# A change to a kernel

A Trainium2 kernel in raw Bass. Each change is traced through the code before it is run; then its result is given, and at the end why.

## The inputs

From the reference program:

~~~python
D_MODEL = 1024
BATCH = 1
SEQ = 256
DEPTH = 1
SSD_INNER = D_MODEL
SSD_HEAD_DIM = 64
SSD_HEADS = SSD_INNER // SSD_HEAD_DIM
SSD_GROUPS = 4
SSD_STATE = 128
SSD_CHUNK = 128
SSD_CONV = 4
SSD_BC = SSD_GROUPS * SSD_STATE
SSD_CONV_CH = SSD_INNER + 2 * SSD_BC
DT_MIN = 0.001
DT_MAX = 0.1
ATT_HEAD_DIM = 64
ATT_HEADS = D_MODEL // 128
ATT_INNER = ATT_HEADS * ATT_HEAD_DIM
Q_BLOCK = 128
N_GROUPS = 4
EXPERTS_PER_GROUP = 4
N_EXPERTS = N_GROUPS * EXPERTS_PER_GROUP
TOP_K = 2
EXPERT_FF = D_MODEL // 2
IN_SIZES = (SSD_INNER, SSD_CONV_CH, SSD_HEADS, ATT_INNER, ATT_INNER, ATT_INNER, ATT_HEADS, D_MODEL, D_MODEL)
N_IN = sum(IN_SIZES)
N_MOD = 6
DEEPNORM_ALPHA = (2 * DEPTH) ** 0.25
DEEPNORM_BETA = (8 * DEPTH) ** -0.25
LN_EPS = 1e-5
DEPTH_2 = 2
HEAD_DIM = 64
ROPE_THETA = 10000.0
NORM_EPS = 1e-6
QUERY_BLOCK = 128
N_MEM = 256
SWA_HEADS = 8
SWA_KV_HEADS = 2
SWA_WINDOW = 128
NSA_HEADS = 8
NSA_KV_GROUPS = 2
NSA_CMP_BLOCK = 32
NSA_CMP_STRIDE = 16
NSA_SEL_BLOCK = 64
def setup_inputs(seed=0):
    out = dict(first_inputs(seed))
    for name, value in second_inputs(seed + 1).items():
        if name != "x":
            out[name + "_2"] = value
    return out
def setup_inputs(seed=0):
    import zlib
    import numpy as np
    out = dict(_drawn_inputs(seed))
    spreads = {}
    factors = {'b_mod': 3.553,
     'conv_b': 5.441,
     'd_skip': 3.688,
     'ssd_norm_w': 4.55,
     'b_router_group': 6.046,
     'b_router_expert': 8.0,
     'swa_sinks_2': 3.651,
     'nsa_pe_k_2': 8.0,
     'mla_q_norm_2': 3.851,
     'norm_xattn_2': 3.464}
    for name, (base, spread) in spreads.items():
        noise = np.random.default_rng([zlib.crc32(name.encode()), seed]).standard_normal(out[name].shape)
        drawn = base * np.exp(spread * noise) if base else spread * noise
        out[name] = jnp.asarray(drawn.astype(out[name].dtype))
    for name, factor in factors.items():
        out[name] = (out[name] * factor).astype(out[name].dtype)
    return out
~~~

## The kernel

This version passes the check below. Parts that the changes do not touch are left out, as marked.

~~~python
from contextlib import ExitStack
import numpy as np
import concourse.bass as bass
from concourse import mybir
F32 = mybir.dt.float32
F32R = mybir.dt.float32r
I32 = mybir.dt.int32
ALU = mybir.AluOpType
ACT = mybir.ActivationFunctionType
AX_X = mybir.AxisListType.X
P = 128
SEQ = 256
TB = SEQ // P
D = 1024
KD = D // P
HALF = 512
# ... lines 17 to 19 left out
SSD_HEADS, SSD_P, SSD_GROUPS, SSD_N = 16, 64, 4, 128
SSD_R = SSD_HEADS // SSD_GROUPS
CONV_TILES = (D + 2 * SSD_GROUPS * SSD_N) // P
CONV_K = 4
FOX_HEADS = 8
# ... lines 25 to 35 left out
LAYERS = 2
HEADS, HD = 8, 64
# ... lines 38 to 40 left out
MLA_Q, MLA_KV, MLA_QK, MLA_ROPE = 384, 256, 96, 32
XH, XD = 4, 128
# ... lines 43 to 48 left out
IN_ORDERS = ([1, 0, 2, 3, 4, 5], [0, 1, 2, 4, 3, 5])
PAIRED = (0, 2)
SLOTS = 3
SLOT = KD * HALF
# ... lines 53 to 55 left out
    def __init__(self, ap, full, free, given=0):
        self.ap, self.full, self.free, self.given = ap, full, free, given
        self.start, self.per, self.uses, self.total = {}, {}, {}, given
    def begin(self, part, per_round):
        self.part, self.start[part], self.per[part], self.uses[part] = part, self.total, per_round, {}
# ... lines 61 to 69 left out
    def nth(self, part, name, rnd=0):
        return self.start[part] + rnd * self.per[part] + self.uses[part][rnd if part == "layer" else 0].index(name) + 1
class Steps:
    def __init__(self, eng, sem):
        self.eng, self.sem, self.base, self.n, self.rnd, self.per = eng, sem, 0, 0, 0, 0
    def begin(self, rnd, per):
        self.n, self.rnd, self.per = 0, rnd, per
    def done(self, ins):
        ins.then_inc(self.sem, 1)
        self.n += 1
    def settle(self):
        self.eng.wait_ge(self.sem, self.base + self.rnd * self.per + self.n)
# ... lines 82 to 85 left out
class Named:
    def __init__(self, sem, **parts):
        self.sem, self.parts, self.start, total = sem, {}, {}, 0
        for part, (rounds, names) in parts.items():
            self.parts[part], self.start[part] = names, total
            total += rounds * len(names[0] if isinstance(names, tuple) else names)
        self.total = total
    def at(self, part, name, rnd=0):
        names = self.parts[part]
        if isinstance(names, tuple):
# ... lines 96 to 104 stand in the diff
LAYER_CHUNKS = ([f"in{i}" for i in IN_ORDERS[0]] + ["g0", "qb", "kvb", "g1", "g2", "cmp", "g3", "g4", "g5"]
                + ["bra", "brb", "brc", "memk", "out0", "out1", "memv", "xq", "xo"]
                + [f"gu{i}" for i in range(KFF // 2)] + [f"fd{i}" for i in range(6)])
FOX_STEPS = [("fox", pp, qb) for pp in range(2) for qb in range(TB)]
# ... lines 109 to 116 left out
FILLERS = {("fox", 0, 0): ("gs0", 0), ("fox", 0, 1): ("gs0", 1)}
# ... lines 118 to 121 left out
    done = sum(GATE_PARTS_AT[:n])
# ... lines 123 to 125 left out
FIRST_SPLIT = [f"xbc{i}" for i in range(4)] + ["q", "k", "v", "z0", "z1", "ga0", "ga1"]
SPLIT = ["bra", "brb", "brc", "memk", "out0", "out1", "memv", "xq", "xo"] + [f"gu{i}" for i in range(KFF // 2)] + [f"fd{i}" for i in range(6)]
SPLITS = ([f"in{i}" for i in IN_ORDERS[0]] + ["g0a", "g0"] + SPLIT[:-1] + ["next in0", "fd5"], [f"in{i}" for i in IN_ORDERS[1][1:]] + ["g0a", "g0"] + SPLIT)
# ... lines 129 to 149 left out
def place_chunks():
    place, at, landed = {}, 0, [0] * SLOTS
    for part, (rounds, names) in PARTS.items():
# ... lines 153 to 160 left out
        landed = [a + rounds * b for a, b in zip(landed, per)]
        at += rounds * len(names)
    return place
PLACE = place_chunks()
# ... lines 165 to 169 left out
def two_blocks(nc, t, out):
    with ExitStack() as ctx, nc.allow_non_contiguous_dma(reason="small vectors turned onto partitions"):
        def sb(name, shape, dt=F32):
            return ctx.enter_context(nc.sbuf_tensor(name, shape, dt))
        def sem(name):
            return ctx.enter_context(nc.semaphore(name))
        ring_at = -(-nc.sbuf_base // 32) * 32
        ring = sb("ring", [P, SLOTS, SLOT])
        x_rows = sb("x_rows", [P, TB, D])
        h_rows_at = -(-nc.sbuf_base // 32) * 32
        h_rows = sb("h_rows", [P, TB, D])
        h_t_at = -(-nc.sbuf_base // 32) * 32
        h_t = sb("h_t", [P, KD, SEQ])
        ident = sb("ident", [P, P])
        tri = sb("tri", [P, SEQ])
# ... lines 185 to 195 left out
        stage = sb("stage", [P, P])
        c_col = sb("c_col", [P, KD])
        c_act = sb("c_act", [P, KD])
        conv_col = sb("conv_col", [P, CONV_TILES * (CONV_K + 1) + KD])
        bias24 = sb("bias24", [P, SSD_HEADS + FOX_HEADS])
        a_log_b = sb("a_log_b", [P, SSD_HEADS])
        d_skip_b = sb("d_skip_b", [P, SSD_HEADS])
        sp = sb("sp", [P, 6, TB, SSD_HEADS + FOX_HEADS])
# ... lines 204 to 233 left out
        strip_head = sb("strip_head", [P, 1])
        arena_at = -(-nc.sbuf_base // 32) * 32
        arena = sb("arena", [P, ARENA])
        ring_r = nc.alloc_sbuf_tensor_at("ring_r", [P, SLOTS, SLOT], F32R, offset=ring_at)
        first_low = nc.alloc_sbuf_tensor_at("first_low", [P, KD, SEQ], F32R, offset=h_rows_at)
# ... lines 239 to 249 left out
        at = 0
        mod = view(at, 6, D)
        xs = view(at, TB, SSD_HEADS, SSD_P)
        at += 6 * D
        b_mod = view(at, 1, 2 * D)
# ... lines 255 to 272 left out
        BIAS_ROW = P - (len(MOD_CHUNKS) - len(MOD_FIRST)) * (HALF // P)
# ... lines 274 to 300 left out
        at = 0
# ... lines 302 to 340 left out
        at = S_AT + 3072
# ... lines 342 to 362 left out
        first_high = view_r("first_high", 6 * D + CONV_TILES * SEQ, KD, SEQ)
# ... lines 364 to 368 left out
        o_low = {"a": view_r("oa_low", LAT_AT - 1024, KF, SEQ), "b": view_r("ob_low", SLOT, KF, SEQ), "c": view_r("oc_low", ROT_AT, KF, SEQ)}
# ... lines 370 to 376 left out
            return Bank(ap, sem(f"{name}_full"), sem(f"{name}_free"))
        G0, G1 = bank("g0", 0, 1), bank("g1", 1, 1)
        S, PT = bank("s", 2, 2), bank("p", 4, 2)
# ... lines 380 to 386 stand in the diff
            if i in MOD_SUMMED and i != 4:
                return (S, PT)[MOD_SUMMED.index(i) % 2]
            if i in (4, 5):
                return G[5 - i]
            if i < len(MOD_FIRST):
                return (S, G0, PT, G1)[i]
            return G[i % 2]
# ... lines 394 to 397 left out
        def mod_cols(i):
            return mod[:, i // 2, i % 2 * HALF:(i % 2 + 1) * HALF]
        def banks_of(part, tag):
            return (S, PT) if part == "layer" and tag in ASIDE else G
# ... lines 402 to 404 left out
        landed = [sem(f"landed{s}") for s in range(SLOTS)]
        in_x, in_small, in_ln, in_stage, in_route = (sem(n) for n in ("in_x", "in_small", "in_ln", "in_stage", "in_route"))
        in_c, in_vec = sem("in_c"), sem("in_vec")
        consts = sem("consts")
# ... lines 409 to 411 left out
        conv_done, conv_tanhed = sem("conv_done"), sem("conv_tanhed")
        angle_ready, sines_ready = sem("angle_ready"), sem("sines_ready")
        sums_exp, forget_ready = sem("sums_exp"), sem("forget_ready")
# ... lines 415 to 424 stand in the diff
        expert_landed = [sem(f"expert_landed_{name}") for name in PAIR_CHUNKS]
        pick_ready, pick_g_ready = sem("pick_ready"), sem("pick_g_ready")
        expert_tanhed = sem("expert_tanhed")
        z_tanhed = sem("z_tanhed")
        norms = ["mix", "qn", "kvn", "mem", "xattn", "ffn"]
        x_ready = Named(sem("x_ready"), mid=(1, ["x0", "x1"]), layer=(LAYERS, ["ffn0", "ffn1"]))
# ... lines 431 to 433 left out
        squares = Named(sem("squares"), first=(1, ["gy0", "gy1"]), layer=(LAYERS, norms), last=(1, ["out0", "out1"]))
        var_ready = Named(sem("var_ready"), first=(1, ["h", "gy0", "gy1", "ln1_0", "h2_0", "ln1_1", "h2_1"]), mid=(1, ["ln2"]), layer=(LAYERS, norms), last=(1, ["out0", "out1"]))
        rstd_ready = Named(sem("rstd_ready"), first=(1, ["h", "gy0", "gy1", "ln1_0", "h2_0", "ln1_1", "h2_1"]), mid=(1, ["ln2"]), layer=(LAYERS, norms), last=(1, ["out0", "out1"]))
        gy_ready = sem("gy_ready")
        rows = Named(sem("rows_ready"), first=(1, ["h_left", "h_right", "gy0", "gy1", "mg0", "mg1", "h2_0", "h2_1"]),
                     layer=(LAYERS, ["swa", "nsa", "twice", "lat", "mk", "blk", "hcv", "mla_v", "ob", "mem", "merged", "xattn"]))
        masked = Named(sem("scores_masked"), first=(1, [step_tag(s) for s in FOX_STEPS]), layer=(LAYERS, [step_tag(s) for s in LAYER_STEPS]))
        probs = Named(sem("probs_ready"), first=(1, [step_tag(s) for s in FOX_STEPS]), layer=(LAYERS, [step_tag(s) for s in LAYER_STEPS]))
# ... lines 442 to 447 left out
        used = {}
        def chunk(eng, part, name, rnd=0):
            slot, count, per = PLACE[part, name]
            eng.wait_ge(landed[slot], count + rnd * per)
            return ring[:, slot, :]
        def high_of(name, rnd):
            return high_w[(name, rnd) if (name, rnd) in high_w else name]
# ... lines 455 to 458 left out
        def keys(w, k, n):
            return w[:, 0:k * n].rearrange("p (k n) -> p k n", n=n)
        block = ctx.enter_context(nc.Block())
        @block.tensor
        def _(pe):
            def claim(b, name, rnd=0):
                v = b.turn(name, rnd)
                if not (isinstance(v, int) and v == 0):
                    pe.wait_ge(b.free, v)
# ... lines 468 to 488 left out
            def weights(part, name, k, n, rnd=0):
                if name in (SPLITS[0] if part == "layer" else FIRST_SPLIT):
                    return split_chunk(name, k, n, rnd, part)
                return keys(chunk(pe, part, name, rnd), k, n)
            def split_chunk(name, k, n, rnd, part="layer"):
                pe.wait_ge(low_ready.sem, low_ready.at(part, *in_round(name, rnd)))
# ... lines 495 to 497 left out
            def product_rows(part, name, tag, lhs, w, nk, lo, n, rnd=0, last=True, blocks=range(TB), midway=None):
                for tb in blocks:
                    b = banks_of(part, tag)[tb]
                    claim(b, tag, rnd)
                    both = passes(lhs, w)
                    for k in range(nk):
                        if midway is not None and tb == blocks[0] and k == nk // 2:
                            midway()
                        for i, (x, a) in enumerate(both):
                            ins = pe.matmul(b.ap[:, 0:n], x[:, k, tb * P:(tb + 1) * P], a[:, k, lo:lo + n],
                                            start=k == 0 and i == 0, stop=k == nk - 1 and i == len(both) - 1)
                    ins.then_inc(b.full, 1)
                if last:
                    used[part, name] = (b, tag)
            def product_turned(part, name, tag, rhs, w, nk, rnd=0, midway=None, second_half=None):
                for f in range(4):
                    b = G[f // 2]
                    if f == 2 and second_half is not None:
                        second_half()
                    if f % 2 == 0:
                        claim(b, tag, rnd)
                    for k in range(nk):
                        if midway is not None and f == 0 and k == nk // 2:
                            midway()
                        both = passes(w, rhs)
                        for i, (a, x) in enumerate(both):
                            ins = pe.matmul(b.ap[:, (f % 2) * SEQ:(f % 2 + 1) * SEQ], a[:, k, f * P:(f + 1) * P], x[:, k, :],
                                            start=k == 0 and i == 0, stop=k == nk - 1 and i == len(both) - 1)
                    if f % 2:
                        ins.then_inc(b.full, 1)
                used[part, name] = (G1, tag)
# ... lines 529 to 553 left out
            def turn_probs(part, step, rnd=0):
# ... lines 555 to 562 left out
                ins.then_inc(PT.full, 1)
            def output_step(part, step, v, rnd=0, width=HD):
                tag, kbs = step_tag(step), keys_of(step) // P
                claim(O, tag, rnd)
                pe.wait_ge(PT.free, PT.nth(part, tag, rnd))
# ... lines 568 to 585 left out
            pe.wait_ge(consts, 1)
            pe.wait_ge(c_ready, 1)
            def modulation(i):
                name, b = MOD_CHUNKS[i], mod_bank(i)
                if i in MOD_SUMMED:
                    pe.wait_ge(mod_parts, MOD_SUMMED.index(i) + 1)
                    claim(b, name)
                    pe.matmul(b.ap[:, 0:HALF], tri[:, P:SEQ], mod_cols(i), start=True, stop=False)
                    used["first", name] = (mod_parts, lambda rnd: MOD_SUMMED.index(i) + 1)
                else:
                    w = keys(chunk(pe, "first", name), KD, HALF)
                    claim(b, name)
                    for k in range(KD):
                        pe.matmul(b.ap[:, 0:HALF], c_act[:, k:k + 1].broadcast_to([P, P]), w[:, k, :], start=k == 0, stop=False)
# ... lines 600 to 632 stand in the diff
                    for i in range(4):
                        ins = pe.transpose(b.ap[:, i * P:(i + 1) * P], piece(4 * j + i), ident[:, :])
                    ins.then_inc(b.full, 1)
            def block_turned(tag, tb):
                for j, b in enumerate((X, O)):
                    pe.wait_ge(b.free, b.nth("first", f"{tag}{tb}{j}"))
            def product_block(name, tb, x):
                b = G[int(name[-1])]
                claim(b, f"{name}b{tb}")
                w = keys(chunk(pe, "first", name), KD, HALF)
# ... lines 643 to 645 left out
                used["first", name] = (b, f"{name}b{tb}")
            pe.wait_ge(in_stage, 16 * 4)
            claim(X, "conv_col")
            n = CONV_TILES * (CONV_K + 1) + KD
            pe.transpose(X.ap[:, 0:n], stage[0:n, :], ident[0:n, 0:n]).then_inc(X.full, 1)
# ... lines 651 to 672 stand in the diff
                    product_turned("first", name, name, x, w, KD)
            modulation(8)
            def gate_half(name, tb):
                product_rows("first", name, name, h_t, keys(chunk(pe, "first", name), KD, HALF), KD, 0, HALF, last=tb == 1, blocks=(tb,))
            for b in G:
# ... lines 678 to 684 left out
            product_wide("first", "att", fox_ot)
# ... lines 686 to 688 left out
            pe.matmul(X.ap[:, 32:64], tri[:, P:SEQ], a_in, start=True, stop=True).then_inc(X.full, 1)
# ... lines 690 to 727 left out
            def inside(c):
# ... lines 729 to 735 left out
                ins.then_inc(PT.full, 1)
# ... lines 737 to 744 left out
            def gy_block(tb):
                pe.wait_ge(rows.sem, rows.at("first", f"gy{tb}"))
                turn_block("gy", tb, lambda k: ssd_y[:, tb, k * P:(k + 1) * P])
            def mg_block(tb):
                pe.wait_ge(rows.sem, rows.at("first", f"mg{tb}"))
# ... lines 750 to 771 left out
            for tb in range(TB):
                pe.wait_ge(rows.sem, rows.at("first", f"h2_{tb}"))
# ... lines 774 to 876 left out
                    pe.wait_ge(x_ready.sem, x_ready.at("layer", f"ffn{r // 2}", l - 1))
# ... lines 878 to 884 left out
            for l in range(LAYERS):
# ... lines 886 to 912 left out
                pe.wait_ge(low_ready.sem, low_ready.at("layer", "g0a", l))
                w = keys(high_of("g0", l), KD, HALF), keys(ring_r[:, PLACE["layer", "g0"][0], :], KD, HALF)
                product_rows("layer", "g0", "g0", (mix_high, mix_low), w, KD, 0, HALF, l,
                             midway=lambda: pe.wait_ge(low_ready.sem, low_ready.at("layer", "g0", l)))
                pe.wait_ge(rows.sem, rows.at("layer", "lat", l))
# ... lines 918 to 928 left out
                pe.wait_ge(rows.sem, rows.at("layer", "twice", l))
                turn_rows("nsc", [pair(kc_twice, 0, i) for i in range(4)], l)
                pe.wait_ge(rows.sem, rows.at("layer", "swa", l))
# ... lines 932 to 967 left out
                    pe.wait_ge(probs.sem, probs.at("layer", step_tag(step), l))
# ... lines 969 to 983 left out
                pe.wait_ge(rows.sem, rows.at("layer", "nsa", l))
# ... lines 985 to 996 left out
                        pe.wait_ge(rows.sem, rows.at("layer", "mla_v", l))
# ... lines 998 to 1005 left out
                        pe.wait_ge(rows.sem, rows.at("layer", "blk", l))
# ... lines 1007 to 1013 left out
                        pe.wait_ge(rows.sem, rows.at("layer", "hcv", l))
# ... lines 1015 to 1024 left out
                        pe.wait_ge(rows.sem, rows.at("layer", "ob", l))
# ... lines 1026 to 1037 left out
                pe.wait_ge(rows.sem, rows.at("layer", "mem", l))
# ... lines 1039 to 1046 left out
                    pe.wait_ge(rows.sem, rows.at("layer", "merged", l))
# ... lines 1048 to 1051 left out
                product_rows("layer", "out0", "out0", (mg_high, h_low), split_chunk("out0", KD, HALF, l), KD, 0, HALF, l,
                             midway=lambda: turned("layer", "mg", 4, l))
# ... lines 1054 to 1056 left out
                pe.wait_ge(rows.sem, rows.at("layer", "xattn", l))
# ... lines 1058 to 1094 left out
                pe.wait_ge(rstd_ready.sem, rstd_ready.at("layer", "ffn", l))
# ... lines 1096 to 1136 left out
        def _(sync):
            last = [None] * SLOTS
            def sources(part, name, rnd):
                def cols(w, lo, n):
# ... lines 1141 to 1169 left out
            def load(part, name, rnd=0):
                slot, before = PLACE[part, name][0], last[PLACE[part, name][0]]
# ... lines 1172 to 1201 left out
            def load_pair(p, q, first=False):
                for j, name in enumerate(PAIR_CHUNKS):
                    where, count = done_with[name]
# ... lines 1205 to 1219 left out
            for s in range(SLOTS):
                where, count = done_with[PAIR_CHUNKS[s]]
# ... lines 1222 to 1233 left out
        def _(pool):
# ... lines 1235 to 1264 left out
            pool.sem_inc(consts, 1)
# ... lines 1266 to 1271 left out
            pool.sem_inc(consts, 1)
# ... lines 1273 to 1280 left out
                pool.wait_ge(var_ready.sem, var_ready.at("first", name))
# ... lines 1282 to 1290 left out
        def _(act):
            st = Steps(act, act_steps)
            act.wait_ge(in_c, 16)
            act.activation(c_act[:, :], c_col[:, :], ACT.Tanh, scale=0.5).then_inc(c_tanh, 1)
            act.dma_start(stage[0:64, :], t["conv_w"][0].rearrange("j (t p) -> (j t) p", p=P)).then_inc(in_stage, 16)
            act.dma_start(stage[64:80, :], t["conv_b"][0].rearrange("(t p) -> t p", p=P)).then_inc(in_stage, 16)
            act.dma_start(stage[80:88, :], t["ssd_norm_w"][0].rearrange("(t p) -> t p", p=P)).then_inc(in_stage, 16)
            act.dma_start(stage[BIAS_ROW:, :], t["b_mod"][0, 2 * D:].rearrange("(t p) -> t p", p=P)).then_inc(in_stage, 16)
            act.dma_start(b_mod[0:1, :, :].rearrange("p a n -> p (a n)"), t["b_mod"][:, 0:2 * D]).then_inc(in_small, 16)
            act.dma_start(x_rows[:, :, :], t["x"][0].rearrange("(b p) n -> p b n", p=P)).then_inc(in_x, 16)
            for dst, src in ((bias24[:, 0:SSD_HEADS], "dt_bias"), (bias24[:, SSD_HEADS:], "forget_b"), (a_log_b[:, :], "a_log"),
                             (d_skip_b[:, :], "d_skip"), (route_b[:, 0:N_GROUPS], "b_router_group"), (route_b[:, N_GROUPS:], "b_router_expert")):
                act.dma_start(dst, t[src].broadcast_to([P, dst.shape[1]])).then_inc(in_vec, 16)
            act.dma_start(pos_i[:, :], t["positions_2"].rearrange("a (b p) -> p (a b)", p=P)).then_inc(in_vec, 16)
            def copy_turned(part, tag, n, dst, rnd=0, size=P):
                for r in range(n):
# ... lines 1307 to 1309 left out
                    act.activation(d, b.ap[0:size, 0:d.shape[1] * SEQ].rearrange("p (k n) -> p k n", n=SEQ), ACT.Copy).then_inc(b.free, 1)
            def take(part, name, dst, func=ACT.Copy, scale=1.0, rnd=0, only=range(2)):
                for i in only:
# ... lines 1313 to 1320 left out
                    act.activation(d, src, func, scale=scale if isinstance(scale, float) else scale[:, i:i + 1]).then_inc(b.free, 1)
# ... lines 1322 to 1324 left out
            def make_high(name, rnd, *free, part="layer"):
                slot, count, per = PLACE[part, name]
                act.wait_ge(landed[slot], count + rnd * per)
                for where, value in free:
                    act.wait_ge(where, value)
                n = chunk_size(name)
                act.activation(high_of(name, rnd)[:, 0:n], ring[:, slot, 0:n], ACT.Copy).then_inc(high_ready.sem, 1)
# ... lines 1332 to 1352 left out
            def attention(part, steps, rnd=0, filler=None, between={}):
                exp_step(part, steps[0], rnd)
                for n, step in enumerate(steps):
# ... lines 1356 to 1360 left out
                    act.wait_ge(PT.full, PT.nth(part, step_tag(step), rnd))
                    act.activation(probs_t[:, 0:nh, 0:kb, :], PT.ap[:, :].rearrange("p (i b n) -> p i b n", i=4, b=2)[:, 0:nh, 0:kb, :], ACT.Copy)\
                        .then_inc(PT.free, 1)
                    if n in between:
                        between[n]()
            def keep_strips(i):
# ... lines 1367 to 1383 stand in the diff
                act.activation(conv_tanh[:, 4 * c:4 * c + 4, :], conv[:, 4 * c:4 * c + 4, :], ACT.Tanh).then_inc(conv_tanhed, 1)
            act.wait_ge(sp_abs, 1)
            act.activation(a_log_b[:, :], a_log_b[:, :], ACT.Exp)
            act.activation(sp[:, 1], sp[:, 1], ACT.Exp, scale=-1.0).then_inc(sp_exp, 1)
            act.wait_ge(sp_one, 1)
            act.activation(sp[:, 3], sp[:, 2], ACT.Ln).then_inc(sp_ln, 1)
            def take_first(name, *how):
                take("first", name, *how)
                if FIRST_SPLIT.index(name) + 2 < len(FIRST_SPLIT):
                    make_high(FIRST_SPLIT[FIRST_SPLIT.index(name) + 2], 0, part="first")
            for i in range(4):
                take_first(f"xbc{i}", lambda j, i=i: xbc_pad[:, 4 * i + 2 * j:4 * i + 2 * j + 2, CONV_K - 1:])
# ... lines 1396 to 1401 left out
            for i in range(2):
                for tb, b in enumerate(G):
                    act.wait_ge(b.full, b.nth("first", f"z{i}"))
                    act.activation(z_silu[:, tb, i * HALF:(i + 1) * HALF], b.ap[:, :], ACT.Tanh, scale=0.5).then_inc(z_tanhed, 1)
# ... lines 1406 to 1410 left out
            def take_gate_half(name, tb):
                b, i = G[tb], int(name[2:])
                act.wait_ge(b.full, b.nth("first", name))
                act.activation(gate_ssd[:, tb, i * HALF:(i + 1) * HALF], b.ap[:, :], ACT.Tanh, scale=0.5).then_inc(b.free, 1)
# ... lines 1415 to 1423 left out
            act.activation(b_rows[:, :, :], O.ap[:, :].rearrange("p (g n) -> p g n", n=SSD_N), ACT.Copy).then_inc(O.free, 1)
# ... lines 1425 to 1429 left out
            act.activation(states[:, :, :], S.ap[:, :].rearrange("p (g n) -> p g n", n=SSD_R * SSD_P), ACT.Copy).then_inc(S.free, 1)
# ... lines 1431 to 1441 left out
            for i, name in enumerate(["ln1_g", "ln1_b", "ln2_g", "ln2_b"]):
                act.dma_start(ln_rows[:, i, :], t[name].broadcast_to([P, D])).then_inc(in_ln, 16)
# ... lines 1444 to 1446 left out
            for i in (6, 7):
                b = mod_bank(i)
                act.wait_ge(b.full, b.nth("first", MOD_CHUNKS[i]))
                act.activation(by_pair(mod_cols(i)), in_pairs(b.ap[:, :]), ACT.Copy).then_inc(b.free, 1)
# ... lines 1451 to 1456 left out
            def layer_vectors(l):
                for lo, name, n in ((G_MIX, "norm_mix_2", KD), (G_XATTN, "norm_xattn_2", KD), (G_MEM, "norm_mem_2", KD), (G_FFN, "norm_ffn_2", KD),
                                    (G_QN, "mla_q_norm_2", 3), (G_KVN, "mla_kv_norm_2", 2)):
                    act.dma_start(stage[lo:lo + n, :], t[name][l].rearrange("(t p) -> t p", p=P)).then_inc(in_layer, 16)
                for lo, name in ((G_PEK, "nsa_pe_k_2"), (G_PEV, "nsa_pe_v_2")):
                    act.dma_start(stage[lo:lo + 16, :], t[name][l].rearrange("(j a) d -> j (a d)", a=2)).then_inc(in_layer, 16)
                act.dma_start(sink_neg[:, :], t["swa_sinks_2"][l].rearrange("(a n) -> a n", a=1).broadcast_to([P, HEADS])).then_inc(in_layer, 16)
# ... lines 1464 to 1466 left out
            def take_tokens(at_q):
                for j, b in enumerate((MO, MX)):
                    act.wait_ge(b.full, at_q)
                    act.activation(taken_t[:, 4 * j:4 * j + 4, :], b.ap[:, :].rearrange("p (k n) -> p k n", n=P), ACT.Copy).then_inc(b.free, 1)
# ... lines 1471 to 1473 left out
            with act.Fori(0, n_pairs) as q:
                act.wait_ge(M0.full, M0.nth("moe", "gate", q))
                act.activation(expert_t[:, 0, :], M0.ap[:, :], ACT.Tanh, scale=0.5).then_inc(expert_tanhed, 1)
                act.wait_ge(M1.full, M1.nth("moe", "turned", q))
                act.activation(pick_t[:, 0, :], M1.ap[:, 0:SEQ], ACT.Copy).then_inc(M1.free, 1)
                take_tokens(MO.nth("moe", "taken", q))
            for l in range(LAYERS):
                def done(tag):
                    b = banks_of("layer", tag)[1]
                    return b.full, b.nth("layer", tag, l)
# ... lines 1484 to 1492 left out
                    act.wait_ge(x_ready.sem, x_ready.at("layer", "ffn1", l - 1))
# ... lines 1494 to 1497 left out
                act.wait_ge(rstd_ready.sem, rstd_ready.at("layer", "mix", l))
                def make_first_gate_high(free):
                    slot, count, per = PLACE["layer", "g0"]
# ... lines 1501 to 1505 left out
                def take_in(i):
                    if i in PAIRED:
                        take("layer", f"in{i}", lambda tb: proj[:, tb, IN_AT[i]:IN_AT[i + 1]].rearrange("p (r f d) -> p f r d", f=2, d=HD),
                             scale=mix_scale[:, 0, :], rnd=l)
# ... lines 1510 to 1520 left out
                act.wait_ge(var_ready.sem, var_ready.at("layer", "qn", l))
# ... lines 1522 to 1537 left out
                def make_gate_high(name, q):
                    slot, count, per = PLACE["layer", name]
# ... lines 1540 to 1548 left out
                act.wait_ge(rows.sem, rows.at("layer", "swa", l))
# ... lines 1550 to 1564 left out
                    act.wait_ge(masked.sem, masked.at("layer", step_tag(step), l))
# ... lines 1566 to 1591 left out
                        act.wait_ge(rows.sem, rows.at("layer", "mla_v", l))
# ... lines 1593 to 1651 left out
                act.wait_ge(x_ready.sem, x_ready.at("layer", f"ffn{tb}", LAYERS - 1))
                act.activation(h_rows[:, tb, :], x_rows[:, tb, :], ACT.Square, accum_out=square_sum[:, tb:tb + 1]).then_inc(squares.sem, 1)
        @block.vector
        def _(dve):
# ... lines 1656 to 1658 left out
            def across(v, n):
                return v.unsqueeze(1).broadcast_to([v.shape[0], n, v.shape[1]])
# ... lines 1661 to 1670 left out
                        dve.wait_ge(x_high.sem, x_high.at("layer", f"{tag}{k // 2}", rnd))
# ... lines 1672 to 1679 left out
            def make_low(name, part="layer", rnd=0):
                n, slot = chunk_size(name), PLACE[part, name][0]
                dve.wait_ge(high_ready.sem, high_ready.at(part, *in_round(name, rnd)))
                dve.tensor_tensor(ring_r[:, slot, 0:n], ring[:, slot, 0:n], high_of(name, rnd)[:, 0:n].bitcast(F32), ALU.subtract).then_inc(low_ready.sem, 1)
# ... lines 1684 to 1704 left out
            def scale_shift(v, scale, shift):
                st.done(dve.tensor_tensor(v, v, across(scale, TB), ALU.mult))
                st.settle()
                return dve.tensor_tensor(v, v, across(shift, TB), ALU.add)
            def mask_step(part, step, rnd=0):
# ... lines 1710 to 1712 left out
                scale = {"mla": MLA_QK, "x": XD}.get(kind, HD) ** -0.5
# ... lines 1714 to 1785 left out
            dve.tensor_scalar(c_act[:, :], c_act[:, :], 0.5, None, ALU.mult).then_inc(c_ready, 1)
            def add_modulation(i):
                slot, count, _ = PLACE["first", MOD_CHUNKS[i]]
                w, total = keys(ring[:, slot, :], KD, HALF), mod_cols(i)
                dve.wait_ge(landed[slot], count)
                for k in range(KD):
                    if k == 0:
                        ins = dve.tensor_scalar(total, w[:, k, :], c_act[:, k:k + 1], None, ALU.mult)
                    else:
                        ins = dve.scalar_tensor_tensor(total, w[:, k, :], c_act[:, k:k + 1], total, ALU.mult, ALU.add)
                    if k < KD - 1:
                        st.done(ins)
                        st.settle()
                ins.then_inc(mod_parts, 1)
# ... lines 1800 to 1811 stand in the diff
            dve.tensor_copy(conv_col[:, nc_:], X.ap[:, nc_:nc_ + KD]).then_inc(X.free, 1)
            dve.wait_ge(in_x, 16)
# ... lines 1814 to 1835 stand in the diff
            dve.wait_ge(sp_exp, 1)
            dve.tensor_scalar(sp[:, 2], sp[:, 1], 1.0, None, ALU.add).then_inc(sp_one, 1)
            dve.wait_ge(sp_one, 1)
            st.done(dve.tensor_scalar(sp[:, 4], sp[:, 2], -1.0, None, ALU.add))
            st.settle()
            st.done(dve.tensor_scalar(sp[:, 5], sp[:, 4], 0.0, None, ALU.is_equal))
            st.settle()
            st.done(dve.tensor_tensor(sp[:, 4], sp[:, 4], sp[:, 5], ALU.add))
            st.settle()
            st.done(dve.reciprocal(sp[:, 4], sp[:, 4]))
            st.done(dve.tensor_tensor(sp[:, 5], sp[:, 5], sp[:, 1], ALU.mult))
            st.settle()
            st.done(dve.tensor_tensor(sp[:, 4], sp[:, 4], sp[:, 1], ALU.mult))
            st.settle()
            dve.wait_ge(sp_ln, 1)
            st.done(dve.tensor_tensor(sp[:, 3], sp[:, 3], sp[:, 4], ALU.mult))
            st.settle()
            st.done(dve.tensor_tensor(sp[:, 3], sp[:, 3], sp[:, 5], ALU.add))
            st.settle()
            st.done(dve.scalar_tensor_tensor(sp[:, 5], sp[:, 0], 0.0, sp[:, 3], ALU.max, ALU.add))
            st.settle()
            st.done(dve.tensor_copy(dt_a[:, 0], sp[:, 5, :, 0:SSD_HEADS]))
# ... lines 1858 to 1864 stand in the diff
                for j in range(CONV_K):
                    for tile in range(4 * c, 4 * c + 4):
                        tap = xbc_pad[:, tile, j:j + SEQ]
                        w = conv_col[:, j * CONV_TILES + tile:j * CONV_TILES + tile + 1]
# ... lines 1869 to 1903 left out
            dve.wait_ge(consts, 1)
# ... lines 1905 to 1939 left out
            for half in range(2):
                for tb, b in enumerate(G):
                    d = gate_att[:, tb, half * HALF:(half + 1) * HALF]
                    dve.wait_ge(b.full, b.nth("first", f"att{half}"))
# ... lines 1944 to 1947 left out
            dve.tensor_tensor(dt_a[:, 4], X.ap[:, 32:64].rearrange("p (t h) -> p t h", t=TB), dt_a[:, 2], ALU.subtract).then_inc(X.free, 1)
# ... lines 1949 to 1979 left out
                dve.wait_ge(squares.sem, squares.at("first", f"gy{tb}"))
                dve.tensor_scalar(var_in[:, one_tb], square_sum[:, one_tb], 1.0 / D, LN_EPS, ALU.mult, ALU.add).then_inc(var_ready.sem, 1)
                dve.wait_ge(rstd_ready.sem, rstd_ready.at("first", f"gy{tb}"))
# ... lines 1983 to 2012 left out
            for tb in range(TB):
                for i, b in enumerate(G):
                    cols = half_of(i)
# ... lines 2016 to 2029 left out
            def joined(tb, i):
                b, cols = G[i], half_of(i)
# ... lines 2032 to 2034 left out
            def summed(tb, i):
                cols = half_of(i)
# ... lines 2037 to 2043 left out
                dve.wait_ge(rstd_ready.sem, rstd_ready.at("first", f"ln1_{tb}"))
# ... lines 2045 to 2053 left out
                dve.wait_ge(rstd_ready.sem, rstd_ready.at("first", f"h2_{tb}"))
# ... lines 2055 to 2173 left out
            with dve.Fori(0, n_pairs) as q:
# ... lines 2175 to 2185 left out
                for half, b in enumerate((MO, MX)):
                    cols = slice(half * HALF, (half + 1) * HALF)
# ... lines 2188 to 2203 left out
            def gained(half):
                cols = slice(half * HALF, (half + 1) * HALF)
# ... lines 2206 to 2211 left out
            def scaled(half):
                cols = slice(half * HALF, (half + 1) * HALF)
# ... lines 2214 to 2231 left out
            for l in range(LAYERS):
                if l:
                    mix_low_half(l, 1)
                dve.wait_ge(squares.sem, squares.at("layer", "mix", l))
                dve.tensor_scalar(var_in[:, :], square_sum[:, :], 1.0 / D, RMS_EPS, ALU.mult, ALU.add).then_inc(var_ready.sem, 1)
                dve.wait_ge(rstd_ready.sem, rstd_ready.at("layer", "mix", l))
# ... lines 2238 to 2270 left out
                dve.wait_ge(rows.sem, rows.at("layer", "swa", l))
# ... lines 2272 to 2278 left out
                for half, name in enumerate(("g0a", "g0")):
                    slot, part = PLACE["layer", "g0"][0], slice(half * SLOT // 2, (half + 1) * SLOT // 2)
                    dve.wait_ge(high_ready.sem, high_ready.at("layer", name, l))
                    dve.tensor_tensor(ring_r[:, slot, part], ring[:, slot, part], high_of("g0", l)[:, part].bitcast(F32), ALU.subtract).then_inc(low_ready.sem, 1)
                st.done(rms_rows("layer", "qn", MLA_Q, RMS_EPS, lambda tb: proj[:, tb, C_QA:C_KV], lambda tb: lat[:, tb, 0:MLA_Q], l))
                rms_rows("layer", "kvn", MLA_KV, RMS_EPS, lambda tb: proj[:, tb, C_KV:C_KR], lambda tb: lat[:, tb, MLA_Q:], l).then_inc(rows.sem, 1)
# ... lines 2285 to 2291 left out
                dve.wait_ge(rows.sem, rows.at("layer", "nsa", l))
# ... lines 2293 to 2305 left out
                def make_blocks():
# ... lines 2307 to 2309 left out
                    for v in range(2):
                        for half in range(2):
                            lanes = slice(HD * half, HD * half + HD)
# ... lines 2313 to 2349 left out
                    dve.wait_ge(probs.sem, probs.at("layer", step_tag(step), l))
# ... lines 2351 to 2438 left out
                        rms_rows("layer", "mem", D, RMS_EPS, lambda tb: mem_rows[:, tb, :], lambda tb: mem_rows[:, tb, :], l).then_inc(rows.sem, 1)
# ... lines 2440 to 2454 left out
                rms_rows("layer", "xattn", D, RMS_EPS, lambda tb: x_rows[:, tb, :], lambda tb: h_rows[:, tb, :], l).then_inc(rows.sem, 1)
# ... lines 2456 to 2470 left out
                dve.wait_ge(squares.sem, squares.at("layer", "ffn", l))
                dve.tensor_scalar(var_in[:, :], square_sum[:, :], 1.0 / D, RMS_EPS, ALU.mult, ALU.add).then_inc(var_ready.sem, 1)
                dve.wait_ge(rstd_ready.sem, rstd_ready.at("layer", "ffn", l))
# ... lines 2474 to 2563 left out
~~~

## The check

Each version is built for the chip and then run in the instruction-level simulator with its race detector on. The run must end, and the outputs must be finite and agree with the reference within bounds. A version can fail by a data race, a semaphore race, a deadlock, NaN or inf, wrong values, a read of memory that it has not written, or a refusal by the build. The simulator fills memory that was never written with NaN and refuses most reads of bytes that still belong to an earlier tile.

## Change 1, to the kernel above

~~~diff
--- before.py
+++ after.py
@@ -96,9 +96,9 @@
             return self.start[part] + rnd * len(names[0]) + names[rnd].index(name) + 1
         return self.start[part] + rnd * len(names) + names.index(name) + 1
 MOD_CHUNKS = [f"mod{i}" for i in range(6 * D // HALF)]
-MOD_FIRST = [MOD_CHUNKS[i] for i in (0, 2, 1, 3)]
+MOD_FIRST = [MOD_CHUNKS[i] for i in (2, 0, 3, 1)]
 MOD_SUMMED = [8, 9, 10, 11, 4]
-FIRST_CHUNKS = (MOD_FIRST + ["dtf"] + [f"xbc{i}" for i in range(4)] + ["q", "k", "v", "z0", "z1", "ga0", "ga1", "mod8", "gs0", "mod9", "mod10", "att",
+FIRST_CHUNKS = (MOD_FIRST + ["xbc0", "dtf"] + [f"xbc{i}" for i in range(1, 4)] + ["q", "k", "v", "z0", "z1", "ga0", "ga1", "mod8", "gs0", "mod9", "mod10", "att",
                 "mod11", "gs1", "mod4", "mod5", "so0", "so1", "o0", "o1", "mod6", "mod7"])
 PAIR_CHUNKS = ["gate0", "gate1", "up0", "up1", "down0", "down1"]
 GATE_CHUNKS = [f"g{i}" for i in range(6)]
@@ -380,7 +380,7 @@
         O, X = bank("o", 6, 1), bank("x", 7, 1)
         G, BANKS = (G0, G1), {"G0": G0, "G1": G1, "S": S, "P": PT, "O": O, "X": X}
         ASIDE = ("in1", "bra1", "brb1", "brc1", "out1", "memv", "xo1")
-        MOD_ORDER = range(len(MOD_FIRST))
+        dt_lanes, group_sel = mod[:, 4, 0:SEQ], mod[:, 5, 0:24]
         def mod_bank(i):
             if i in (9, 10):
                 return G[i - 9]
@@ -415,10 +415,10 @@
         seg_exp, seg_cut, decay_ready = sem("seg_exp"), sem("seg_cut"), sem("decay_ready")
         conv_ready, xdt_ready = sem("conv_ready"), sem("xdt_ready")
         route_in, route_out = sem("route_in"), sem("route_out")
-        high_ready = Named(sem("high_ready"), first=(1, FIRST_SPLIT), layer=(LAYERS, SPLITS))
-        low_ready = Named(sem("low_ready"), first=(1, FIRST_SPLIT), layer=(LAYERS, SPLITS))
+        high_ready = Named(sem("high_ready"), first=(1, ["xbc0a"] + FIRST_SPLIT), layer=(LAYERS, SPLITS))
+        low_ready = Named(sem("low_ready"), first=(1, ["xbc0a"] + FIRST_SPLIT), layer=(LAYERS, SPLITS))
         x_high = Named(sem("x_high"), layer=(LAYERS, SPLIT_X))
-        first_low_ready = sem("first_low_ready")
+        first_low_ready, dt_lanes_ready = sem("first_low_ready"), sem("dt_lanes_ready")
         ff_high_ready, ff_low_ready = sem("ff_high_ready"), sem("ff_low_ready")
         gate_tanhed, ff_used = sem("gate_tanhed"), sem("ff_used")
         picked_ready, rounds_ready, sums_cleared, alpha_ready = sem("picked_ready"), sem("rounds_ready"), sem("sums_cleared"), sem("alpha_ready")
@@ -600,33 +600,36 @@
                     used["first", name] = (b, name)
                 modulation_end(i)
             def modulation_end(i):
-                name, b = MOD_CHUNKS[i], mod_bank(i)
-                if i == MOD_ORDER[0]:
-                    pe.wait_ge(in_small, 16)
-                    pe.wait_ge(in_stage, 16 * 4)
-                if i < len(MOD_FIRST):
-                    ins = pe.matmul(b.ap[:, 0:HALF], tri[0:1, P:SEQ], b_mod[0:1, 0, i * HALF:(i + 1) * HALF], start=False, stop=True)
-                else:
-                    for j in range(HALF // P):
-                        row = BIAS_ROW + (i - len(MOD_FIRST)) * (HALF // P) + j
-                        ins = pe.matmul(b.ap[:, j * P:(j + 1) * P], ident[BIAS_ROW:, row:row + 1].broadcast_to([P - BIAS_ROW, P]), stage[BIAS_ROW:, :],
-                                        start=False, stop=j == HALF // P - 1)
+                b = mod_bank(i)
+                for j in range(HALF // P):
+                    row = BIAS_ROW + (i - len(MOD_FIRST)) * (HALF // P) + j
+                    ins = pe.matmul(b.ap[:, j * P:(j + 1) * P], ident[BIAS_ROW:, row:row + 1].broadcast_to([P - BIAS_ROW, P]), stage[BIAS_ROW:, :],
+                                    start=False, stop=j == HALF // P - 1)
                 ins.then_inc(b.full, 1)
             def mod_strips(i):
                 name, b = MOD_CHUNKS[i], mod_bank(i)
+                biased = i < len(MOD_FIRST)
+                claim(b, f"{name}s")
+                if biased:
+                    pe.wait_ge(in_small, 16)
+                    pe.matmul(b.ap[0:32, 0:HALF], tri[0:1, P:P + 32], b_mod[0:1, 0, i * HALF:(i + 1) * HALF], start=True, stop=False)
                 w = keys(chunk(pe, "first", name), KD, HALF)
-                claim(b, f"{name}s")
                 for k in range(KD):
                     lanes = slice(32 * (k % 4), 32 * (k % 4) + 32)
-                    ins = pe.matmul(b.ap[lanes, 0:HALF], c_act[:, k:k + 1].broadcast_to([P, 32]), w[:, k, :], start=k < 4, stop=k >= 4)
+                    ins = pe.matmul(b.ap[lanes, 0:HALF], c_act[:, k:k + 1].broadcast_to([P, 32]), w[:, k, :],
+                                    start=k < 4 and not (biased and k == 0), stop=k >= 4)
                 ins.then_inc(b.full, 1)
                 used["first", name] = (b, f"{name}s")
             def strips_sum(i):
                 b = mod_bank(i)
                 claim(b, MOD_CHUNKS[i])
                 pe.wait_ge(consts, 2)
-                pe.matmul(b.ap[:, 0:HALF], strip_head[:, 0:1].broadcast_to([P, P]), mod_cols(i), start=True, stop=False)
-                modulation_end(i)
+                summed = i < len(MOD_FIRST)
+                ins = pe.matmul(b.ap[:, 0:HALF], strip_head[:, 0:1].broadcast_to([P, P]), mod_cols(i), start=True, stop=summed)
+                if summed:
+                    ins.then_inc(b.full, 1)
+                else:
+                    modulation_end(i)
             def turn_block(tag, tb, piece):
                 for j, b in enumerate((X, O)):
                     claim(b, f"{tag}{tb}{j}")
@@ -651,22 +654,39 @@
             def h_half(half):
                 pe.wait_ge(rows.sem, rows.at("first", ("h_left", "h_right")[half]))
                 turn_rows("h", [lambda tb, k=k: h_rows[:, tb, k * P:(k + 1) * P] for k in range(4 * half + 4)], first=2 * half)
+            mod_strips(2)
             mod_strips(0)
-            mod_strips(2)
+            strips_sum(2)
+            mod_strips(3)
             strips_sum(0)
-            strips_sum(2)
             mod_strips(1)
+            strips_sum(3)
             h_half(0)
             strips_sum(1)
-            mod_strips(3)
-            strips_sum(3)
             h_half(1)
             turned("first", "h", 4)
             w = chunk(pe, "first", "dtf")[:, 0:KD * 24].rearrange("p (k n) -> p k n", n=24)
-            product_rows("first", "dtf", "dtf", h_t, w, KD, 0, 24)
+            claim(S, "dtfs")
+            for k in range(KD):
+                ins = pe.matmul(S.ap[32 * (k % 4):32 * (k % 4) + 24, 0:SEQ], w[:, k, :], h_t[:, k, :], start=k < 4, stop=k >= 4)
+            ins.then_inc(S.full, 1)
+            used["first", "dtf"] = (S, "dtfs")
+            def lanes_sum():
+                pe.wait_ge(dt_lanes_ready, 1)
+                claim(PT, "dtf")
+                for tb in range(TB):
+                    ins = pe.matmul(PT.ap[:, tb * HALF:tb * HALF + 24], dt_lanes[:, tb * P:(tb + 1) * P], group_sel, start=True, stop=True)
+                ins.then_inc(PT.full, 1)
+            def right_half():
+                pe.wait_ge(first_low_ready, 2)
+                pe.wait_ge(low_ready.sem, low_ready.at("first", "xbc0"))
+            x = first_high, first_low
             pe.wait_ge(first_low_ready, 1)
-            for name in FIRST_SPLIT:
-                w, x = weights("first", name, KD, HALF), (first_high, first_low)
+            pe.wait_ge(low_ready.sem, low_ready.at("first", "xbc0a"))
+            w = keys(high_of("xbc0", 0), KD, HALF), keys(ring_r[:, PLACE["first", "xbc0"][0], :], KD, HALF)
+            product_turned("first", "xbc0", "xbc0", x, w, KD, midway=right_half, second_half=lanes_sum)
+            for name in FIRST_SPLIT[1:]:
+                w = weights("first", name, KD, HALF)
                 if name in ("v", "z0", "z1", "ga0", "ga1"):
                     product_rows("first", name, name, x, w, KD, 0, HALF)
                 else:
@@ -1367,17 +1387,22 @@
                 b = mod_bank(i)
                 act.wait_ge(b.full, b.nth("first", f"{MOD_CHUNKS[i]}s"))
                 act.activation(mod_cols(i), b.ap[:, 0:HALF], ACT.Copy).then_inc(b.free, 1)
-            for i in (0, 2, 1):
+            def make_first_high(half):
+                slot, count, _ = PLACE["first", "xbc0"]
+                part = slice(half * SLOT // 2, (half + 1) * SLOT // 2)
+                act.wait_ge(landed[slot], count)
+                act.activation(high_of("xbc0", 0)[:, part], ring[:, slot, part], ACT.Copy).then_inc(high_ready.sem, 1)
+            for i in (2, 0, 3, 1):
                 keep_strips(i)
             for r in range(4):
                 if r == 2:
-                    keep_strips(3)
-                    make_high("xbc0", 0, part="first")
+                    make_first_high(0)
                 b = (X, O)[r % 2]
                 act.wait_ge(b.full, b.nth("first", f"h{r}"))
                 for dst in (h_t, first_high):
                     ins = act.activation(dst[:, 2 * r:2 * r + 2, :], b.ap[:, :].rearrange("p (k n) -> p k n", n=SEQ), ACT.Copy)
                 ins.then_inc(b.free, 1)
+            make_first_high(1)
             make_high("xbc1", 0, (rows.sem, rows.at("first", "h_right")), part="first")
             def conv_gate(c):
                 act.wait_ge(conv_done, c + 1)
@@ -1800,12 +1825,19 @@
             def take_modulation(i):
                 b = mod_bank(i)
                 dve.wait_ge(b.full, b.nth("first", MOD_CHUNKS[i]))
-                plus = 0.0 if i // 2 in (0, 3) else 1.0
+                plus = 0.0 if i // 2 == 3 else 1.0
                 dst, src = mod_cols(i), b.ap[:, 0:HALF]
                 if i // 2 == 4:
                     dst, src = by_pair(dst), in_pairs(src)
                 dve.tensor_scalar(dst, src, plus, None, ALU.add).then_inc(b.free, 1)
             dve.wait_ge(c_ready, 1)
+            dve.wait_ge(consts, 1)
+            st.done(dve.memset(dt_lanes, 0.0))
+            st.done(dve.tensor_copy(group_sel, ident[:, 0:24]))
+            for g in range(1, 4):
+                st.settle()
+                st.done(dve.tensor_tensor(group_sel, group_sel, ident[:, 32 * g:32 * g + 24], ALU.add))
+            st.settle()
             dve.wait_ge(X.full, X.nth("first", "conv_col"))
             nc_ = CONV_TILES * (CONV_K + 1)
             st.done(dve.tensor_scalar(conv_col[:, 0:nc_], X.ap[:, 0:nc_], 0.5, None, ALU.mult))
@@ -1814,22 +1846,40 @@
             layer_norm("first", "h", x_rows, h_rows)
             layer_norm_end("first", "h", x_rows, h_rows)
             for half, name in enumerate(("h_left", "h_right")):
-                cols = slice(half * HALF, (half + 1) * HALF)
-                for i in (half, 2 + half):
-                    take_modulation(i)
-                for i in (half, 2 + half):
-                    dve.wait_ge(mod_bank(i).free, mod_bank(i).nth("first", MOD_CHUNKS[i]))
-                scale_shift(h_rows[:, :, cols], mod[:, 1, cols], mod[:, 0, cols]).then_inc(rows.sem, 1)
-            make_low("xbc0", "first")
+                v = h_rows[:, :, half * HALF:(half + 1) * HALF]
+                scale, shift = MOD_CHUNKS[2 + half], MOD_CHUNKS[half]
+                b, b_shift = mod_bank(2 + half), mod_bank(half)
+                dve.wait_ge(b.full, b.nth("first", scale))
+                dve.scalar_tensor_tensor(v, across(b.ap[:, 0:HALF], TB), 1.0, v, ALU.add, ALU.mult).then_inc(b.free, 1)
+                dve.wait_ge(b.free, b.nth("first", scale))
+                dve.wait_ge(b_shift.full, b_shift.nth("first", shift))
+                dve.tensor_tensor(v, v, across(b_shift.ap[:, 0:HALF], TB), ALU.add).then_inc(rows.sem, 1)
+                dve.wait_ge(rows.sem, rows.at("first", name))
+                dve.sem_inc(b_shift.free, 1)
             for b, r in ((X, 2), (O, 3)):
-                dve.wait_ge(b.free, b.nth("first", f"h{r}"))
-            dve.tensor_tensor(first_low[:, :, :], h_t[:, :, :], first_high[:, :, :].bitcast(F32), ALU.subtract).then_inc(first_low_ready, 1)
+                dve.wait_ge(b.full, b.nth("first", f"h{r}"))
+            for half, name in enumerate(("xbc0a", "xbc0")):
+                for b, r in ((X, 2 * half), (O, 2 * half + 1)):
+                    dve.wait_ge(b.free, b.nth("first", f"h{r}"))
+                tiles = slice(half * KD // 2, (half + 1) * KD // 2)
+                dve.tensor_tensor(first_low[:, tiles, :], h_t[:, tiles, :], first_high[:, tiles, :].bitcast(F32), ALU.subtract).then_inc(first_low_ready, 1)
+                slot, part = PLACE["first", "xbc0"][0], slice(half * SLOT // 2, (half + 1) * SLOT // 2)
+                dve.wait_ge(high_ready.sem, high_ready.at("first", name))
+                dve.tensor_tensor(ring_r[:, slot, part], ring[:, slot, part], high_of("xbc0", 0)[:, part].bitcast(F32), ALU.subtract).then_inc(low_ready.sem, 1)
+            dve.wait_ge(S.full, S.nth("first", "dtfs"))
+            for g in range(4):
+                lanes = slice(32 * g, 32 * g + 24)
+                st.done(dve.tensor_copy(dt_lanes[lanes, :], S.ap[lanes, 0:SEQ]))
+            st.settle()
+            dve.sem_inc(S.free, 1)
+            dve.sem_inc(dt_lanes_ready, 1)
+            make_low("xbc1", "first")
             dve.wait_ge(in_vec, 16 * 7)
-            for tb, b in enumerate(G):
-                dve.wait_ge(b.full, b.nth("first", "dtf"))
-                dve.tensor_tensor(sp[:, 0, tb, :], b.ap[:, 0:24], bias24[:, :], ALU.add).then_inc(b.free, 1)
-            for b in G:
-                dve.wait_ge(b.free, b.nth("first", "dtf"))
+            dve.wait_ge(PT.full, PT.nth("first", "dtf"))
+            st.done(dve.tensor_tensor(sp[:, 0, 0, :], PT.ap[:, 0:24], bias24[:, :], ALU.add))
+            dve.tensor_tensor(sp[:, 0, 1, :], PT.ap[:, HALF:HALF + 24], bias24[:, :], ALU.add).then_inc(PT.free, 1)
+            st.settle()
+            dve.wait_ge(PT.free, PT.nth("first", "dtf"))
             st.done(dve.tensor_scalar(sp[:, 0, :, SSD_HEADS:], sp[:, 0, :, SSD_HEADS:], -1.0, None, ALU.mult))
             st.settle()
             dve.scalar_tensor_tensor(sp[:, 1], sp[:, 0], -1.0, sp[:, 0], ALU.mult, ALU.max).then_inc(sp_abs, 1)
@@ -1858,7 +1908,6 @@
             st.done(dve.tensor_scalar(sp[:, 5, :, SSD_HEADS:], sp[:, 5, :, SSD_HEADS:], HD ** 0.5, None, ALU.mult))
             st.settle()
             dve.scalar_tensor_tensor(dt_a[:, 1], dt_a[:, 0], -1.0, across(a_log_b[:, :], TB), ALU.mult, ALU.mult).then_inc(forget_ready, 1)
-            make_low("xbc1", "first")
             def convolve(c):
                 for b in G:
                     dve.wait_ge(b.free, b.nth("first", f"xbc{c}"))
~~~

### Trace

1. Hunks in order.
- `MOD_FIRST` becomes mod2, mod0, mod3, mod1; `FIRST_CHUNKS` puts `xbc0` before `dtf`: ring order.
- `MOD_ORDER` goes; `dt_lanes = mod[:, 4, 0:SEQ]` and `group_sel = mod[:, 5, 0:24]` alias the arena's `mod`.
- `high_ready` and `low_ready` gain "xbc0a"; new semaphore `dt_lanes_ready`.
- `modulation_end` keeps only the stage rows; `mod_strips` puts the bias first in strip 0; `strips_sum` closes its own group.
- PE order is 2,0,3,1; dtf becomes 24-lane strips in S, then `lanes_sum` into PT; xbc0 is split in halves.
- ACT: `make_first_high(0)` and `(1)`, strips in order 2,0,3,1.
- DVE: `dt_lanes` and `group_sel` setup, fused modulation from PSUM, halved lows, lane copies, `make_low("xbc1")` moved up.

2. Banks. `mod_bank` for i<4 is (S, G0, PT, G1)[i]: mod0 S, mod1 G0, mod2 PT, mod3 G1. The DVE takes `mod_bank(2 + half)` as scale: PT, then G1; shift: S, then G0. The old code used `mod[:, 1]` (chunks 2, 3) as scale and `mod[:, 0]` as shift, and the indices agree.

3. Is the bias still added once? In `mod_strips`, `tri[0:1, P:P + 32]` against `b_mod[0:1, 0, i * HALF:...]` writes partitions 0-31 with `start=True`. Then k=0 runs with `start=False`, so it adds in quadrant 0; k=1..3 start their own quadrants, and k=4..7 accumulate. `start` clears only the bank × quadrant written, per the Trainium skill's PSUM page, so strips 1-3 leave the bias alone. `strip_head` then sums one row per strip (its fill is in left-out pool lines), so the bias enters once. `b_mod` is `view(at, 1, 2 * D)`; its row 0 spans 2048 columns, and i up to 3 reads 1536:2048. The `tri` row is the all-ones block's first row, as the removed bias line also used. `in_small` at 16 is waited before the read.

4. Does that early bias matmul need `consts`? `pe.wait_ge(consts, 1)` heads the PE program, and `tri` was used under the same wait. The removed `in_stage` wait in `modulation_end` is covered by `pe.wait_ge(in_stage, 16 * 4)` ahead of the conv_col transpose, before any `modulation_end`. That closes.

5. Aliasing of `mod`: rows 4 and 5 are 4096..6143 of the arena. `mod[:, 4]` is chunks 8, 9 and `mod[:, 5]` chunks 10, 11. `add_modulation(8)` writes `mod_cols(8)` = `mod[:, 4, 0:HALF]`, over `dt_lanes`. Its calls lie in left-out DVE lines, after the printed conv section or in it; `lanes_sum` must have read by then. The DVE waits `PT.full` at nth "dtf" before it goes on to sp, so any later `mod` write on DVE follows the read. `xs = view(at, TB, SSD_HEADS, SSD_P)` starts at the same 0 and spans 2048 words, mod rows 0-1. Other views at that offset are not printed in full; `b_mod` starts at 6*D, where `first_high` also sits at `6 * D + CONV_TILES * SEQ`. Neither reaches rows 4-5.

6. Setup on DVE: `dve.wait_ge(consts, 1)` before reading `ident`. The later `consts, 1` wait in the left-out middle stays, harmless. Is consts at 1 the point where `ident` is filled? PE transposes with `ident` after the same `consts, 1`, so yes. `group_sel` is `ident[:,0:24]` plus `ident[:,32:56]`, `[:,64:88]`, `[:,96:120]`: column c has ones at c, 32+c, 64+c, 96+c. Each add is behind `st.settle()`. Shapes [128,24] agree. The memset and the first copy write disjoint rows. `dt_lanes` zeroes lanes 24-31 of each strip, which keeps NaN out of the 128-lane contraction.

7. dtf strips: `S.ap[32*(k%4):+24, 0:SEQ]`, lhsT `w[:, k, :]` [128,24], rhs `h_t[:, k, :]` [128,256]: output [24,256]. Starts at 0/32/64/96 are legal column tiles. Four quadrants, each with its own start; k≥4 accumulates. `lanes_sum`: lhsT `dt_lanes[:, 128 cols]`, rhs `group_sel` [128,24], out [128,24] at PT columns 0 and 512; PT has two banks (`bank("p", 4, 2)`), so tb=1 falls in bank 5. One wide free count serves both. `inc` on the last matmul is sound because matmuls complete in order.

8. Is S free for "dtfs"? S's earlier turns are mod0s (freed by ACT) and mod0. The DVE frees mod0 by `dve.sem_inc(b_shift.free, 1)` after waiting on `rows` for its own add. That increment comes from a sequencer instruction, and the wait proves the read ended. PT's previous turn, mod2, is freed by the `scalar_tensor_tensor`. G1 and G0 likewise. The ordering of turns is in left-out Bank code, and whether "dtfs" on S and "dtf" on PT are registered cannot be seen. `nth` looks names up in `uses`; `claim(b, name)` calls `b.turn`, which sits in lines 61-69, left out. The printed constructor holds `self.uses[part] = ... {}`, and `begin` takes no name list, which fits names recorded as `claim` calls `turn`; PE is traced ahead of ACT and DVE. Nothing printed contradicts that.

9. Bank order by hand: S is mod0s, mod0, dtfs; PT mod2s, mod2, dtf; G1 mod3s, mod3, xbc0; G0 mod1s, mod1, xbc0. Each has one free increment per turn: ACT's `keep_strips`, then DVE, and for xbc0 on G0 and G1 ACT's `take_first`. In `convolve`'s neighbours nothing still asks for `b.nth("first", "dtf")` on G.

10. Deadlock, early part. PE's `h_half(0)` waits h_left, which needs PT mod2 and S mod0 full: `strips_sum(2)` and `(0)` precede it. ACT does `keep_strips` 2,0,3,1 before h0, and PE issues all four `mod_strips` before `h_half(0)`. `strips_sum(1)` follows `h_half(0)` and needs only ACT's copy of 1. DVE half 1 needs G1 mod3 and G0 mod1, both issued before `h_half(1)`. No cycle.

11. Ring by hand over three slots: mod2 s0, mod0 s1, mod3 s2, mod1 s0, xbc0 s1, dtf s2, xbc1 s0, xbc2 s1, xbc3 s2. xbc0 needs mod0 released, which happens at its strips. dtf needs mod3. xbc1 needs mod1. The moved `make_low("xbc1")` waits `high_ready` for xbc1, and ACT makes that after `make_first_high(1)` and h_right, with no wait on DVE's later work. It progresses.

12. xbc0 halves. `SLOT // 2` = 2048 words = 4 k-tiles of 512, and the PE crosses at `k == nk // 2` = 4, where `right_half` waits `first_low_ready` 2 and `low_ready` xbc0. Before that it waits 1 and "xbc0a". Operands k<4 touch tiles 0-3 only. On DVE, half 0 waits X and O free for h0, h1, which cover tiles 0-3 of `h_t` and `first_high`; half 1 waits h2, h3. `ins.then_inc` on ACT's second copy comes after the `h_t` copy, and queues there are strict FIFO. The low count order is xbc0a, xbc0, xbc1, as in the `Named` list; ACT's high order is the same, so `take_first`'s index still yields xbc2 after xbc0.

13. `second_half` at f=2: `lanes_sum` waits `dt_lanes_ready`, raised by DVE after S full, copies and `st.settle()`. DVE's wait for `PT.full` comes later, and PE reaches `lanes_sum` without ACT taking xbc0. ACT's `sp_abs` wait precedes `take_first`; DVE raises `sp_abs` after PT. No cycle.

14. Could a later high copy land on `dt_lanes`? xbc2's high is made after both G halves of xbc0 are taken, and G1's full follows `lanes_sum`. xbc1's high may run before, gated only by h_right; the size is 4096 words. `high_w` is left out, so its offset cannot be checked; at arena 0 it would end exactly at `mod[:, 4]`. The same goes for xbc0's.

15. Fused modulation: does it read `h_rows` before `layer_norm_end`'s last write completes? The removed code waited on its own `free` increments between, which also drained earlier DVE work. Now only `b.full`, raised by PE, stands there. Whether `layer_norm_end` settles is in left-out lines; the VectorE page says a same-engine read-after-write needs a semaphore, so this stays open. Inside the new pair, `dve.wait_ge(b.free, b.nth("first", scale))` orders multiply then add. Operands are one PSUM and one SBUF tensor, legal for VectorE.

16. PSUM collisions: the strips' column tiles write disjoint quadrants, and DVE reads only after full. `sp[:, 0, 1, :]` is covered by the PT.free wait, `sp[:, 0, 0, :]` by `st.settle()`.

17. Weighing: no printed line yields a fault. The riskiest new access is `dt_lanes` inside `mod`, closed on the PE side by `pe.wait_ge(dt_lanes_ready, 1)` and on reuse by DVE's wait on `PT.full`. What remains is an unseen settle in `layer_norm_end` and unseen high offsets. The forecast is that the version passes.

Verdict before the run: it passes the check (chance of passing: 75 in 100).

### Result

The version passed the check. It also gave the right result on a Trainium2 chip.

## Why change 1 passed

A near version failed with a data race:

~~~text
RaceCondition: Single-core race (core 0)
WRITE(first_low_50) without proper synchronization with prior op READ(h_rows) which is PE instruction #50, but this WRITE is only synchronized with PE instructions through #49.
Prior Instruction I-152 :  PE Matmult wait:S[x_free]>=2 out=[dt.float32@ps_x_set:[[512, 128], [1, 128]]] in=[dt.float32@ident_set:[[128, 128], [1, 128]], dt.float32@h_rows_set+512:[[2048, 128], [1, 128]]] start_tensor_calc=True stop_tensor_calc=True is_transpose=True tile_size=(128, 128) tile_position=(0, 0) 
[cut]
~~~

From that version to this one:

~~~diff
--- before.py
+++ after.py
@@ -1857,4 +1857,6 @@
                 dve.wait_ge(rows.sem, rows.at("first", name))
                 dve.sem_inc(b_shift.free, 1)
+            for b, r in ((X, 2), (O, 3)):
+                dve.wait_ge(b.full, b.nth("first", f"h{r}"))
             for half, name in enumerate(("xbc0a", "xbc0")):
                 for b, r in ((X, 2 * half), (O, 2 * half + 1)):
~~~

`first_low` is allocated at `offset=h_rows_at`, and both tensors hold 2048 words per partition. The first half, `first_low[:, tiles, :]` with tiles 0 to 3, fills 4 × 256 = 1024 words, which is all of `h_rows[:, 0, :]`. `h_half(1)` still transposes columns 512 to 1023 of that block. Waiting for h0 and h1 to be freed therefore does not cover this read.

The line that keeps it right stands before the half loop: `dve.wait_ge(b.full, b.nth("first", f"h{r}"))` for `(X, 2), (O, 3)`. A full count of h2 and h3 means the transposes have read `h_rows`. `turn_rows` is left out, so that its increment sits on the last transpose of each bank is likely. The PSUM page says PSUM matmuls complete in program order and engine-attached updates fire on completion.

The near version differs only by lacking these two lines. Its message names WRITE(first_low_50) against READ(h_rows) by PE instruction #50, a transpose from `h_rows_set+512`, with synchronization only through #49. That is `h_half(1)`, likely its first transpose.

The old code was protected by waiting `b.free` for h2 and h3 before one write of all of `first_low`. The rule comes from the code's aliasing and the message.

The trace in hindsight. The forecast was right, but the reasons miss the real risk. Step 12 decides it: it records that half 0 "waits X and O free for h0, h1" and omits the h2 and h3 full waits and the overlap of `first_low` with `h_rows`. Step 17's "riskiest new access is `dt_lanes`" is therefore false: it is the first `first_low` write.

Step 5: "`b_mod` starts at 6*D, where `first_high` also sits" is false; 6144 + 16 × 256 = 10240. Step 8: "The printed constructor holds" is false; that assignment is in `begin`.

Steps 3, 8, 11, 14 and 15 rest partly on left-out lines. The clean run settles, for the simulator, the open doubts over `layer_norm_end` and the high offsets; the chip result was right too.

To carry over. When one write into an aliased buffer is split into halves with earlier waits, map each half onto the old tensor's words and check that every remaining read of those words is waited for, not only the reads that feed that half.
